# A change to a kernel

A Trainium2 kernel in raw Bass. Each change is traced through the code before it is run; then its result is given, and at the end why.

## The inputs

From the reference program:

~~~python
D_MODEL = 2048
BATCH = 1
SEQ = 256
DEPTH = 2
GRID_W = 64
CTX_LEN = 256
HEAD_DIM = 128
AXIS_DIM = HEAD_DIM // 2
N_Q_HEADS = 8
N_KV_HEADS = 2
ATTN_W = N_Q_HEADS * HEAD_DIM
KV_W = N_KV_HEADS * HEAD_DIM
CONV_W = D_MODEL - ATTN_W
SHORT_K = 3
KV_LO = ATTN_W
KV_HI = ATTN_W + 2 * KV_W
EVEN_IN_W = KV_HI + 3 * CONV_W
HYENA_W = D_MODEL
FILTER_BANDS = 16
FILTER_EMB = 1 + 2 * FILTER_BANDS
FILTER_HIDDEN = 64
FILTER_MOD_SHIFT = 0.05
D_FF = 4 * D_MODEL
ROPE_THETA = 10000.0
Q_BLOCK = 128
EPS = 1e-6
N_EVEN = (DEPTH + 1) // 2
N_ODD = DEPTH // 2
LAST_CTX_READ = ((DEPTH - 1) // 2) * 2
kernel_name = 'hybrid_gqa_shortconv_hyena_dit'
~~~

The reference program's inputs, by name, type and shape:

~~~text
x: float32 [1, 256, 2048]
c: float32 [1, 2048]
ctx: float32 [1, 256, 2048]
c_ctx: float32 [2048]
mod_w: float32 [2, 2048, 12288]
mod_b: float32 [2, 12288]
norm_mix_g: float32 [2, 2048]
norm_ffn_g: float32 [2, 2048]
ffn_w1: float32 [2, 2048, 8192]
ffn_w2: float32 [2, 8192, 2048]
ev_w_in: float32 [1, 2048, 4608]
ev_q_norm: float32 [1, 128]
ev_k_norm: float32 [1, 128]
ev_conv_w: float32 [1, 3, 1024]
ev_w_out: float32 [1, 2048, 2048]
od_w_in: float32 [1, 2048, 6144]
od_conv_w: float32 [1, 3, 6144]
od_conv_b: float32 [1, 6144]
od_f_w1: float32 [1, 33, 64]
od_f_b1: float32 [1, 64]
od_f_freq: float32 [1, 64]
od_f_w2: float32 [1, 64, 64]
od_f_b2: float32 [1, 64]
od_f_w3: float32 [1, 64, 4096]
od_f_decay: float32 [1, 4096]
od_skip: float32 [1, 2048]
od_w_out: float32 [1, 2048, 2048]
final_g: float32 [2048]
~~~

## The kernel

This version passes the check below. Parts that the changes do not touch are left out, as marked.

~~~python
import math
from contextlib import ExitStack
import concourse.bass as bass
import numpy as np
from concourse import mybir
ALU = mybir.AluOpType
ACT = mybir.ActivationFunctionType
AX = mybir.AxisListType
F32 = mybir.dt.float32
F32R = mybir.dt.float32r
ds = bass.ds
P = 128
D_MODEL = 2048
T = 256
NCH = D_MODEL // P
HEAD_DIM = 128
N_Q = 8
N_KV = 2
ATTN_W = N_Q * HEAD_DIM
KV_W = N_KV * HEAD_DIM
CONV_W = D_MODEL - ATTN_W
KV_HI = ATTN_W + 2 * KV_W
D_FF = 4 * D_MODEL
GRID_W = 64
BANDS = 16
FEMB = 1 + 2 * BANDS
FHID = 64
EPS = 1e-6
SCALE = HEAD_DIM ** -0.5
NF = 2 * T
TWO_PI = 2 * math.pi
U_KV = 0
U_Q = 1
U_CONV = 3
U_EVOUT = 9
U_F0 = 13
U_D = 45
U_ODOUT = 57
U_F1 = 61
U_END = 93
START = 8
MU_F0 = 12
MU_D = 32
MU_F1 = 36
EIGHT = [(0, i) for i in range(8)]
def share(n, units, mods):
    return [(c // 8, c % 8) for c in range(n * mods * 8 // units, (n + 1) * mods * 8 // units)]
VEC = {}
NVEC = 0
# ... lines 50 to 54 left out
TAB = {}
NTAB = 0
# ... lines 57 to 59 left out
SCR = 7168
NORM_STEPS = (17, 34, 51, 119, 136, 204)
ROT_INDEX = {0: 0, 2: 1, 3: 2, 4: 3, 5: 4}
TWO_PI_PARTS = (6.28125, 0.0019350051879882812, 3.0199159795074593e-07)
ROUND = 1.5 * 2.0 ** 23
PI_IN = 3.1415925
class Steps:
    def __init__(self, eng, sem):
        self.eng, self.sem, self.base, self.n = eng, sem, 0, 0
    def done(self, ins):
        ins.then_inc(self.sem, 1)
        self.n += 1
        return self.base + self.n
    def wait(self, mark):
        self.eng.wait_ge(self.sem, mark)
    def last(self):
        return self.base + self.n
    def loop(self, count, per, start=0):
        return _StepsLoop(self, count, per, start)
class _StepsLoop:
    def __init__(self, steps, count, per, start):
        self.s, self.count, self.per, self.start = steps, count, per, start
    def __enter__(self):
        s = self.s
        self.base0 = s.base + s.n
        self.cm = s.eng.Fori(self.start, self.start + self.count)
        i = self.cm.__enter__()
        s.base, s.n = (i - self.start) * self.per + self.base0 if self.start else i * self.per + self.base0, 0
        return i
    def __exit__(self, *e):
        s = self.s
        if e[0] is None:
            assert s.n == self.per, (s.n, self.per)
        r = self.cm.__exit__(*e)
        s.base, s.n = self.base0 + self.count * self.per, 0
        return r
def kernel_body(nc, x_in, ctx_in, vec_in, tab_in, fwd_in, rope_in, inv_in, small_in, fw3_in, decay_in,
                    mod_first, mod_rest, ffn_w1, ffn_w2, ev_w_in, ev_w_out, od_w_in, od_w_out, out):
    stack = ExitStack()
    with stack:
        def sb(name, shape, dt=F32):
            return stack.enter_context(nc.sbuf_tensor(name, shape, dt))
        def sem(name):
            return stack.enter_context(nc.semaphore(name))
        x = sb("x", [P, NCH, T])
        act_a = sb("act_a", [P, NCH, 2 * T], F32R)
        act_b = sb("act_b", [P, NCH, 2 * T], F32R)
        w_raw = sb("w_raw", [P, 4, 4 * 512])
        w_hi = sb("w_hi", [P, 2, 4 * 512], F32R)
        w_lo = sb("w_lo", [P, 2, 4 * 512], F32R)
# ... lines 110 to 115 left out
        mv = sb("mv", [P, 192])
# ... lines 117 to 120 left out
        summed = sb("summed", [P, 4, T + 2])
        worked = sb("worked", [P, 4, T])
# ... lines 123 to 125 left out
        acc = [stack.enter_context(nc.psum_tensor(f"acc{i}", [P, 512], F32)) for i in range(4)]
        aux = [stack.enter_context(nc.psum_tensor(f"aux{i}", [P, 512], F32)) for i in range(4)]
        k_dram = nc.dram_tensor("k_freq", [4, P, 4, 512], F32, kind="Internal").ap()
        def v_(name, a=0, n=None):
            o, m = VEC[name]
            return vec[:, o + a:o + a + (m if n is None else n)]
# ... lines 132 to 149 left out
        kT = scr[:, 2048:3072].rearrange("p (g s) -> p g s", g=N_KV)
# ... lines 151 to 153 left out
        vT = scr[:, 5120:6144].rearrange("p (g s) -> p g s", g=N_KV)
# ... lines 155 to 158 left out
        def pair(n):
            return kT[:, :, n * T:n * T + T] if n < 2 else qT[:, 2 * n - 4:2 * n - 2, :]
# ... lines 161 to 167 left out
        def center_of(slot):
            return summed[:, slot, 1:T + 1]
        def V(name):
            return slice(VEC[name][0], VEC[name][0] + 1)
        def x_items(shift):
            return [(x, rstd, gm, lambda k: mv[:, shift + k:shift + k + 1], act_a, k) for k in range(NCH)]
# ... lines 174 to 185 left out
        hi_done = sem("hi_done")
        lo_done = sem("lo_done")
        hi_used = sem("hi_used")
        ws_free = sem("ws_free")
        psum_full = sem("psum_full")
        psum_free = sem("psum_free")
        ctx_full = sem("ctx_full")
        ctx_free = sem("ctx_free")
        dve_s = sem("dve_s")
        act_s = sem("act_s")
        m_steps = sem("m_steps")
        m_pair = sem("m_pair")
        silu_full = sem("silu_full")
# ... lines 199 to 265 left out
            def raw_free(u, kg):
                if kg == 3:
                    sp.wait_ge(row_full, u)
                else:
                    sp.wait_ge(raw_used, u * 3 + (kg - 2))
            def mod_tiles(tiles):
                for mu, i in tiles:
                    if not (isinstance(mu, int) and mu == 0 and i < 2):
                        sp.wait_ge(m_steps, mu * 8 + (i - 1))
                    sp.dma_start(m_raw[:, i % 2, :], mod_rest[ds(mu * 512 + i // 2 * P, P), i % 2 * 1024:i % 2 * 1024 + 1024])\
                        .then_inc(m_landed[i % 2], 16)
# ... lines 277 to 288 left out
            def mods(mu, tiles=EIGHT):
                return [(mu + m, i) for m, i in tiles]
            def mod_block(u, first=False):
                for kg in range(4):
                    if not first:
                        raw_free(u, kg)
                    sp.dma_start(w_raw[:, kg, :].rearrange("p (c n) -> p c n", c=4),
                                 mod_first[kg * 512:kg * 512 + 512, ds(u * 512, 512)]
                                 .rearrange("(c p) n -> p c n", p=P)).then_inc(landed[kg], 16)
# ... lines 298 to 314 left out
            def mlp0(q, u, mu):
                for n in range(8):
                    w, row, col = (ffn_w1, 0, q * 2048) if n < 4 else (ffn_w2, q * 2048, 0)
                    if n:
                        before = mods(mu, share(n - 1, 8, 5))
                    else:
                        before = () if isinstance(q, int) else mods(mu - 5, share(7, 8, 5))
                    unit(u + n, w, row, col + n % 4 * 512, mods(mu, share(n, 8, 5)), before)
            def mlp1(q, u, mod=None):
                unit(u, ffn_w1, D_MODEL, q * 2048, mod(0) if mod else ())
                with sp.Fori(1, 4) as m:
                    unit(u + m, ffn_w1, D_MODEL, q * 2048 + m * 512, mod(m) if mod else (), mod(m - 1) if mod else ())
                unit(u + 4, ffn_w2, q * 2048 + D_FF, 0, (), mod(3) if mod else ())
                with sp.Fori(1, 4) as m:
                    unit(u + m + 4, ffn_w2, q * 2048 + D_FF, m * 512)
# ... lines 330 to 332 left out
            def hyena(j, before):
                for n, col in enumerate((1, 2, 0)):
                    unit(j * 3 + (U_D - 3 + n), od_w_in, 0, j * 512 + (col * D_MODEL - 512),
                         mods(j + (MU_D - 1), share(n, 3, 1)),
                         mods(j + (MU_D - 1), share(n - 1, 3, 1)) if n else before)
# ... lines 338 to 347 left out
                sp.wait_ge(out_ready, 4 * n + 4)
                sp.dma_start(out[:, 4 * n:4 * n + 4, :], scr[:, 1024 * n:1024 * n + 1024]
                             .rearrange("p (k t) -> p k t", k=4)).then_inc(out_stored, 16)
            sp.wait_ge(out_stored, 64)
        @block.tensor
        def _(pe):
            def gemm(u, rhs, ready=None, with_ctx=False, mid=None, first=False, n=T):
                for kg in range(4):
                    pe.wait_ge(hi_done, u * 4 + (kg + 1))
                    if ready is not None:
                        s, base, per = ready
                        pe.wait_ge(s, base + per * 4 * (kg + 1))
                    for part, w_part, parts in (("hi", w_hi, (0, n)), ("lo", w_lo, (0,))):
                        if part == "lo":
                            pe.wait_ge(lo_done, u * 4 + (kg + 1))
                        for ft in range(4):
                            if part == "hi" and kg == 0 and not first:
                                pe.wait_ge(psum_free, u * 4 + (ft - 3))
                            for kc in range(4):
                                k = 4 * kg + kc
                                w = w_part[:, kg % 2, kc * 512 + ft * P:kc * 512 + ft * P + P]
                                for a in parts:
                                    start, stop = k == 0 and part == "hi" and a == 0, k == 15 and part == "lo"
                                    if with_ctx:
                                        mm = pe.matmul(aux[ft][:, 0:n], w, act_b[:, k, a:a + n], start=start, stop=stop)
                                        if stop:
                                            mm.then_inc(ctx_full, 1)
                                    mm = pe.matmul(acc[ft][:, 0:n], w, rhs[:, k, a:a + n], start=start, stop=stop)
                            if part == "lo" and kg == 3:
                                mm.then_inc(psum_full, 1)
                        if part == "hi":
                            mm.then_inc(hi_used, 1)
                        elif kg < 3:
                            mm.then_inc(ws_free, 1)
                    if kg == 1 and mid:
                        mid()
            def norm(n):
                pe.wait_ge(sq_steps, NORM_STEPS[n])
                for tt in range(2):
                    mm = pe.matmul(aux[0][:, tt:tt + 1], sq_sum[:, tt * P:tt * P + P], ones[:, 0:1],
                                   start=True, stop=True)
                mm.then_inc(ms_full, 1)
                pe.wait_ge(diag_ready, n + 1)
                pe.matmul(aux[1][:, 0:T], ones, sq_sum[:, :], start=True, stop=True).then_inc(bc_full, 1)
            pe.wait_ge(small_landed, 16)
            pe.matmul(aux[2][0:FHID, 0:T], feats[:, T:T + FHID], feats[:, 0:T], start=True, stop=True)\
                .then_inc(z_full, 1)
            pe.wait_ge(sin_done, 1)
            pe.matmul(aux[3][0:FHID, 0:T], fw2, mlp_t[:, 2, :], start=True, stop=True).then_inc(z_full, 1)
            pe.wait_ge(sin_done, 3)
            pe.wait_ge(silu_ready, 1)
# ... lines 399 to 412 left out
            def spectrum(j):
                pe.wait_ge(filt_made, j * 2 + 2)
                for r in range(4):
                    for tt in range(2):
                        mm = pe.matmul(aux[r][:, :], fwd_first[:, tt, r * P:r * P + P],
                                       (f_sum if r < 2 else f_dif)[:, tt, :], start=(tt == 0), stop=(tt == 1))
                    mm.then_inc(kf_full, 1)
# ... lines 420 to 429 left out
            def mod_turn(u, tt, first):
                pe.wait_ge(row_copied, u + 1)
                if not first:
                    pe.wait_ge(mc_ready, u - 1)
                for ft in range(4):
                    mm = pe.matmul(acc[2 + tt][:, 2 * ft:2 * ft + 2], rows[:, tt, ft * P:ft * P + P], ident[0:2, 0:2],
                                   start=True, stop=True)
                mm.then_inc(row_turned, 1)
            def startup(j, first=False, rows_made=False):
                for tt in range(2):
                    if not rows_made:
                        mod_rows(j * 2 + tt, tt, first)
                    filters(j, tt, first)
                    mod_turn(j * 2 + tt, tt, first)
                spectrum(j)
# ... lines 445 to 498 left out
            def scores(i):
                h, qt = divmod(i, 2)
                if i >= 2:
                    pe.wait_ge(exp_done, i - 1)
                pe.matmul(aux[i % 2][:, :], qT[:, h, qt * P:qt * P + P], kT[:, h // 4, :],
                          start=True, stop=True).then_inc(s_full, 1)
            def turn(i):
                pe.wait_ge(p_ready, i + 1)
                if i >= 2:
                    pe.wait_ge(pt_copied, i - 1)
                for kc in range(4):
                    mm = pe.transpose(acc[i % 2][:, kc * P:kc * P + P], prob[:, i % 2, kc * P:kc * P + P], ident)
                mm.then_inc(pt_full, 1)
            def mix(h):
                pe.wait_ge(pt_copied, 2 * h + 2)
                if h >= 2:
                    pe.wait_ge(b_made, h - 1)
                for kc in range(4):
                    mm = pe.matmul(acc[2 + h % 2][:, 0:T], vtok[:, h // 4, kc, :], probT[:, h % 2, kc, :],
                                   start=(kc == 0), stop=(kc == 3))
                mm.then_inc(o_full, 1)
# ... lines 520 to 543 left out
            def inverse(j):
                pe.wait_ge(yf_ready, j * 2 + 2)
                for ct in range(4):
                    for r in range(4):
                        mm = pe.matmul(aux[ct // 2][:, ct % 2 * T:ct % 2 * T + T], yf[:, r, ct * P:ct * P + P],
                                       inv[:, r, :], start=(r == 0), stop=(r == 3))
                    mm.then_inc(y_full, 1)
            def turn(j):
                pe.wait_ge(u_ready, j * 4 + 4)
                pe.wait_ge(b_made, j * 4 + 80)
                for tt in range(2):
                    for ft in range(4):
                        mm = pe.transpose(aux[tt][:, ft * P:ft * P + P], u_blk[:, ft, tt * P:tt * P + P], ident)
                    mm.then_inc(ut_full, 1)
            def hyena(j, first=False):
                for n in range(3):
                    gemm(j * 3 + (U_D + n), act_a, (normed, 48, 1),
                         mid=(None if first else (lambda: inverse(j - 1)), None, lambda: turn(j))[n])
                pe.wait_ge(ut_ready, j * 2 + 2)
                for r in range(4):
                    for tt in range(2):
                        mm = pe.matmul(aux[r][:, :], fwd[:, tt, r * P:r * P + P], uT[:, tt, :],
                                       start=(tt == 0), stop=(tt == 1))
                    mm.then_inc(u_full, 1)
# ... lines 568 to 582 left out
        def _(dve):
            own = Steps(dve, dve_s)
            TT, TS, STT = dve.tensor_tensor, dve.tensor_scalar, dve.scalar_tensor_tensor
# ... lines 586 to 594 left out
            def mod_tiles(tiles):
                for mu, i in tiles:
# ... lines 597 to 600 left out
                    if i == 7:
# ... lines 602 to 604 left out
                        TT(mv[:, ds(mu * 4 + 32, 4)], m_part[:, 8:12],
                           vec[:, ds(mu * 4 + (VEC["mod_b"][0] + 32), 4)], ALU.add).then_inc(mv_ready, 1)
            def body(u, fetched, post=None, mod=None, tiles=EIGHT, mid=None, last=False):
                tiles = [] if mod is None else [(mod + m, i) for m, i in tiles]
                part = [tiles[len(tiles) * i // 4:len(tiles) * (i + 1) // 4] for i in range(4)]
                mod_tiles(part[0])
                lo(u, 2)
                if mid:
                    mid()
                mod_tiles(part[1])
                lo(u, 3)
                mod_tiles(part[2])
                if not last:
                    lo(u + 1, 0)
                mod_tiles(part[3])
                fetched()
                if not last:
                    lo(u + 1, 1)
                if post:
                    post()
            def fetch(u, ft, dst):
                dve.wait_ge(psum_full, u * 4 + (ft + 1))
                dve.tensor_copy(dst, acc[ft][:, 0:T]).then_inc(psum_free, 1)
            def center(ft):
                return summed[:, ft, 1:T + 1]
            def low(dst, b):
                for ft in range(4):
                    dve.wait_ge(b_hi, b + (ft + 1))
                    c = dst(ft)
                    TT(act_b[:, c, T:2 * T], worked[:, ft, :], act_b[:, c, 0:T].bitcast(F32), ALU.subtract)\
                        .then_inc(b_made, 1)
            def sums(u):
                for ft in range(4):
                    fetch(u, ft, center(ft))
            def hidden(u, m, b):
                for ft in range(4):
                    dve.wait_ge(psum_free, u * 4 + (ft + 1))
                    STT(out=worked[:, ft, :], in0=center(ft), scalar=0.0, in1=center(ft), op0=ALU.max, op1=ALU.mult)\
                        .then_inc(b_val, 1)
                low(lambda ft: ds(m * 4 + ft, 1), b)
            def clear_squares(n17):
                dve.wait_ge(sq_steps, n17) if not (isinstance(n17, int) and n17 == 0) else None
                dve.memset(sq_sum[:, :], 0.0).then_inc(sq_steps, 1)
            def add_squares(step, sq, slots):
                for i, slot in enumerate(slots):
                    dve.wait_ge(sq_act, sq + (i + 1))
                    dve.wait_ge(sq_steps, step + i)
                    TT(sq_sum[:, :], sq_sum[:, :], worked[:, slot, :], ALU.add).then_inc(sq_steps, 1)
            def residual(u, m, gate, gates=None):
                if gates is not None:
                    dve.wait_ge(mv_ready, gates)
                for ft in range(4):
                    dve.wait_ge(psum_full, u * 4 + (ft + 1))
                    xc = x[:, ds(m * 4 + ft, 1), :].rearrange("p o t -> p (o t)")
                    STT(out=xc, in0=acc[ft][:, 0:T], scalar=mv[:, ds(m * 4 + (gate + ft), 1)], in1=xc,
                        op0=ALU.mult, op1=ALU.add).then_inc(psum_free, 1)
            def x_squares(xu, step):
                add_squares(step, xu * 4 + 32, range(4))
            def root(width, src, n, full, var, rootr, div):
                dve.wait_ge(full, n)
                s = [stat[:, i, 0:width] for i in range(6)]
                TS(s[0], src, 1.0 / div, EPS, ALU.mult, ALU.add).then_inc(var, 1)
                dve.wait_ge(rootr, n if var is var_ready else 1)
                own.wait(own.done(dve.reciprocal(s[2], s[1])))
                own.wait(own.done(TT(s[3], s[2], s[2], ALU.mult)))
                own.wait(own.done(TT(s[4], s[3], s[0], ALU.mult)))
                own.wait(own.done(TS(s[5], s[4], -0.5, 1.5, ALU.mult, ALU.add)))
                own.wait(own.done(TT(s[3], s[2], s[5], ALU.mult)))
            def norm(n):
                root(2, aux[0][:, 0:2], n + 1, ms_full, var_ready, root_ready, D_MODEL)
                for tt in range(2):
                    ins = TS(sq_sum[:, tt * P:tt * P + P], ident, stat[:, 3, tt:tt + 1], None, ALU.mult)
                ins.then_inc(diag_ready, 1)
            def modulate(base, items, n_rstd):
                dve.wait_ge(rstd_ready, n_rstd)
                for i in range(len(items) + 2):
                    if i < len(items):
                        src, r, g, _, dst, k = items[i]
                        if i >= 4:
                            dve.wait_ge(normed, base + i - 3)
                        STT(out=center(i % 4), in0=src[:, k, :], scalar=g[:, k:k + 1], in1=r[:, :],
                            op0=ALU.mult, op1=ALU.mult).then_inc(xn_ready, 1)
                    if i >= 2:
                        _, _, _, shift, dst, k = items[i - 2]
                        dve.wait_ge(nrm_hi, base + i - 1)
                        STT(out=dst[:, k, T:2 * T], in0=center((i - 2) % 4), scalar=shift(k),
                            in1=dst[:, k, 0:T].bitcast(F32), op0=ALU.add, op1=ALU.subtract).then_inc(normed, 1)
            def gain(dst, scale, g):
                own.wait(own.done(STT(out=dst[:, :], in0=scale, scalar=1.0, in1=g, op0=ALU.add, op1=ALU.mult)))
# ... lines 694 to 708 left out
            def first_modulation(u, tt):
                dve.wait_ge(row_turned, u + 1)
                dve.tensor_copy(mc[:, :, ds(u * 4, 4)], acc[2 + tt][:, 0:8].rearrange("p (f s) -> p s f", s=2))\
                    .then_inc(mc_ready, 1)
            def windowed(j, tt):
                dve.wait_ge(win_ready, j * 2 + (tt + 1))
                for i in range(2):
                    mark = own.done(STT(out=filt[:, i, :], in0=win[:, i, :], scalar=0.05, in1=aux[i][:, :],
                                        op0=ALU.add, op1=ALU.mult))
                own.wait(mark)
                own.done(TT(f_sum[:, tt, :], filt[:, 0, :], filt[:, 1, :], ALU.add))
                TT(f_dif[:, tt, :], filt[:, 0, :], filt[:, 1, :], ALU.subtract).then_inc(filt_made, 1)
            def startup(j):
                for tt in range(2):
                    windowed(j, tt)
                    first_modulation(j * 2 + tt, tt)
# ... lines 725 to 740 left out
            own.done(dve.memset(summed[:, :, 0:1], 0.0))
            own.wait(own.done(dve.memset(summed[:, :, T + 1:T + 2], 0.0)))
            lo(0, 0, True)
            lo(0, 1, True)
            modulate(0, ctx_items, 2)
            dve.wait_ge(normed, 32)
            for s in k_stored:
                dve.wait_ge(s, 64)
            def keys_values():
                for ft in range(4):
                    fetch(U_KV, ft, (kT if ft < 2 else vT)[:, ft % 2, 0:T])
                for ft in range(4):
                    dve.wait_ge(ctx_full, ft + 1)
                    dve.tensor_copy((kT if ft < 2 else vT)[:, ft % 2, T:2 * T], aux[ft][:, 0:T])\
                        .then_inc(ctx_free, 1)
            dve.wait_ge(silu_wide, 4)
            body(U_KV, keys_values, mod=0)
            def queries(m):
                for ft in range(4):
                    fetch(m + U_Q, ft, qT[:, ds(m * 4 + ft, 1), :].rearrange("p o t -> p (o t)"))
# ... lines 761 to 765 left out
            def diagonals(n):
                if n >= 2:
                    dve.wait_ge(hbc_full, n - 1)
                for i in range(4):
                    ins = TS(diag[:, n % 2, i * P:i * P + P], ident, stat[:, 3, 4 * n + i:4 * n + i + 1], None, ALU.mult)
                ins.then_inc(hdiag_ready, 1)
            def two(ap):
                return ap.rearrange("p (i t) -> p i t", i=2)
            def rotate(n):
                m = ROT_INDEX[n]
                dve.wait_ge(rot_full, m + 1)
                tmp = two(worked[:, :, :].rearrange("p f t -> p (f t)")[:, m % 2 * 512:m % 2 * 512 + 512])
                own.done(TT(tmp, two(acc[2 + m % 2][:, :]), sin2, ALU.mult))
                own.wait(own.done(TT(pair(n), pair(n), cos2, ALU.mult)))
                TT(pair(n), pair(n), tmp, ALU.add).then_inc(head_ready, 1)
# ... lines 781 to 790 left out
            def largest(i):
                p = i % 2
                dve.wait_ge(s_full, i + 1)
                own.wait(own.done(dve.tensor_reduce(hstat[:, p:p + 1], aux[p][:, :], AX.X, ALU.max)))
                TS(hstat[:, 2 + p:3 + p], hstat[:, p:p + 1], -SCALE, None, ALU.mult).then_inc(negmax_ready, 1)
            def normalize(i):
                p = i % 2
                dve.wait_ge(exp_done, i + 1)
                own.wait(own.done(dve.reciprocal(hstat[:, 6 + p:7 + p], hstat[:, 4 + p:5 + p])))
                TS(prob[:, p, :], prob[:, p, :], hstat[:, 6 + p:7 + p], None, ALU.mult).then_inc(p_ready, 1)
            def head_low(h):
                dve.wait_ge(b_hi, h + 1)
                TT(act_b[:, h, T:2 * T], acc[2 + h % 2][:, 0:T], act_b[:, h, 0:T].bitcast(F32), ALU.subtract)\
                    .then_inc(b_made, 1)
# ... lines 805 to 827 left out
            def gate_c(j):
                for ft in range(4):
                    fetch(j * 3 + U_CONV, ft, c_blk[:, ft, :])
            def conv_u(j):
                u = j * 3 + (U_CONV + 1)
                for ft in range(4):
                    dve.wait_ge(psum_free, u * 4 + (ft + 1))
                    mark = own.done(TT(center(ft), center(ft), c_blk[:, ft, :], ALU.mult))
                own.wait(mark)
                conv(lambda ft: y_blk[:, ft, :], None, lambda k: j * 4 + (VEC["ev_conv"][0] + 8 * k), None)
            def gate_b(j):
                u = j * 3 + (U_CONV + 2)
                own.wait(own.last())
                for ft in range(4):
                    dve.wait_ge(psum_free, u * 4 + (ft + 1))
                    TT(worked[:, ft, :], center(ft), y_blk[:, ft, :], ALU.mult).then_inc(b_val, 1)
                low(lambda ft: ds(j * 4 + (8 + ft), 1), j * 4 + 8)
            with own.loop(2, 16) as j:
                body(j * 3 + U_CONV, lambda: gate_c(j), None, j * 3 + 3)
                body(j * 3 + (U_CONV + 1), lambda: sums(j * 3 + (U_CONV + 1)), lambda: conv_u(j), j * 3 + 4)
                body(j * 3 + (U_CONV + 2), lambda: sums(j * 3 + (U_CONV + 2)), lambda: gate_b(j), j * 3 + 5)
            clear_squares(34)
            dve.wait_ge(mv_ready, 4)
            with own.loop(3, 0) as m:
                body(m + U_EVOUT, lambda: residual(m + U_EVOUT, m, 32), lambda: x_squares(m, m * 4 + 35), m + 9)
            body(U_EVOUT + 3, lambda: residual(U_EVOUT + 3, 3, 32), lambda: x_squares(3, 47))
            def next_input(n, base, layer, shift, g):
                norm(n)
                gain(gm, mv[:, shift + 16:shift + 32], v_(g, 16 * layer, 16))
                modulate(base, x_items(shift), n + 1)
            def mlp0(q, u, mu, xu, step):
                for n in range(8):
                    if n == 4:
                        clear_squares(step)
                    v, tiles = u + n, share(n, 8, 5)
                    if n >= 4:
                        body(v, lambda: residual(v, n - 4, 80, 9 + n),
                             lambda: x_squares(xu + (n - 4), step + (n * 4 - 15)), mu, tiles)
                    else:
                        body(v, lambda: sums(v), lambda: hidden(v, n, q * 16 + (16 + n * 4)), mu, tiles)
            def mlp(q, u, layer, f0, xu, step, mod=None, final=False):
                with own.loop(4, 0) as m:
                    body(u + m, lambda: sums(u + m), lambda: hidden(u + m, m, q * 16 + f0 + m * 4), mod(m) if mod else None)
                clear_squares(step)
                if mod:
                    dve.wait_ge(mv_ready, MU_F1 + 4)
                gate = 80 + 96 * layer
                n = 3 if final else 4
                with own.loop(n, 0) as m:
                    body(u + m + 4, lambda: residual(u + m + 4, m, gate), lambda: x_squares(xu + m, step + m * 4 + 1))
                if final:
                    body(u + 7, lambda: residual(u + 7, 3, gate), lambda: x_squares(xu + 3, step + 13), last=True)
            dve.wait_ge(mv_ready, 12)
            next_input(2, 32, 0, 48, "ffn_g")
            with own.loop(4, 0) as q:
                mlp0(q, q * 8 + U_F0, q * 5 + MU_F0, q * 4 + 4, q * 17 + 51)
            dve.wait_ge(mv_ready, MU_D)
            next_input(3, 48, 1, 96, "mix_g")
            def od_conv(dst, col, j):
                conv(dst, None, lambda k: j * 4 + (VEC["od_conv"][0] + 48 * k + col), j * 4 + (VEC["od_conv_b"][0] + col))
            def load_sums(u):
                dve.wait_ge(psum_free, u * 4 + 4)
            def x1_in(j):
                load_sums(j * 3 + U_D)
                od_conv(lambda ft: u_blk[:, ft, :], 16, j)
            def v_in(j):
                load_sums(j * 3 + (U_D + 1))
                od_conv(lambda ft: worked[:, ft, :], 32, j)
                marks = own.last() - 3
                for ft in range(4):
                    own.wait(marks + ft)
                    TT(u_blk[:, ft, :], u_blk[:, ft, :], worked[:, ft, :], ALU.mult).then_inc(u_ready, 1)
            def x0_in(j):
                load_sums(j * 3 + (U_D + 2))
                od_conv(lambda ft: x0_blk[:, ft, :], 0, j)
# ... lines 903 to 919 left out
            def convolved(j):
                for ct in range(4):
                    dve.wait_ge(y_full, j * 4 + (ct // 2 * 2 + 2))
                    mark = own.done(STT(out=center(ct), in0=u_blk[:, ct, :], scalar=vec[:, ds(j * 4 + (VEC["skip"][0] + ct), 1)],
                                        in1=aux[ct // 2][:, ct % 2 * T:ct % 2 * T + T], op0=ALU.mult, op1=ALU.add))
                for ct in range(4):
                    own.wait(mark - 3 + ct)
                    TT(worked[:, ct, :], center(ct), x0_blk[:, ct, :], ALU.mult).then_inc(b_val, 1)
                low(lambda ft: ds(j * 4 + ft, 1), j * 4 + 80)
            def hyena(j, first=False):
                for n, post in enumerate((x1_in, v_in, x0_in)):
                    body(j * 3 + (U_D + n), lambda: sums(j * 3 + (U_D + n)), lambda: post(j),
                         j + MU_D, share(n, 3, 1),
                         mid=None if n or first else (lambda: convolved(j - 1)))
                product(j)
            hyena(0, True)
            with own.loop(3, 50, 1) as j:
                hyena(j)
            clear_squares(119)
            gate = 96 + 32
            body(U_ODOUT, lambda: residual(U_ODOUT, 0, gate), lambda: x_squares(20, 120), mid=lambda: convolved(3))
            with own.loop(3, 0, 1) as m:
                body(m + U_ODOUT, lambda: residual(m + U_ODOUT, m, gate), lambda: x_squares(m + 20, m * 4 + 120))
            dve.wait_ge(mv_ready, MU_F1)
            next_input(4, 64, 1, 144, "ffn_g")
            mlp(0, U_F1, 1, 96, 24, 136, lambda m: m + MU_F1)
            with own.loop(2, 0, 1) as q:
                mlp(q, q * 8 + U_F1, 1, 96, q * 4 + 24, q * 17 + 136)
            mlp(3, 24 + U_F1, 1, 96, 36, 51 + 136, final=True)
            norm(5)
            dve.wait_ge(rstd_ready, 6)
            for k in range(NCH):
                if k >= 4:
                    dve.wait_ge(out_ready, k - 3)
                TT(center(k % 4), x[:, k, :], rstd[:, :], ALU.mult).then_inc(xn_ready, 1)
        @block.scalar
        def _(act):
            own = Steps(act, act_s)
            def f(out_, in_, func, **kw):
                return act.activation(out_, in_, func, **kw)
            def hi(u, kg, first=False):
                act.wait_ge(landed[kg], u * 16 + (16 * START + 16))
                if not first:
                    act.wait_ge(hi_used, u * 4 + (kg - 1))
                    act.wait_ge(lo_done, u * 4 + (kg - 1))
                f(w_hi[:, kg % 2, :], w_raw[:, kg, :], ACT.Copy).then_inc(hi_done, 1)
            def body(u, evac=None, mid=None, late_mid=None, last=False):
                hi(u, 2)
                if mid:
                    mid()
                hi(u, 3)
                if late_mid:
                    late_mid()
                if not last:
                    hi(u + 1, 0)
                    hi(u + 1, 1)
                if evac:
                    evac()
            def high(dst, val):
                for ft in range(4):
                    act.wait_ge(b_val, val + (ft + 1))
                    f(act_b[:, dst(ft), 0:T], worked[:, ft, :], ACT.Copy).then_inc(b_hi, 1)
            def squares(u, m):
                for ft in range(4):
                    act.wait_ge(psum_free, u * 4 + (ft + 1))
                    f(worked[:, ft, :], x[:, ds(m * 4 + ft, 1), :].rearrange("p o t -> p (o t)"), ACT.Square)\
                        .then_inc(sq_act, 1)
            def norm(n, dst):
                act.wait_ge(var_ready, n + 1)
                f(stat[:, 1, 0:2], stat[:, 0, 0:2], ACT.Sqrt).then_inc(root_ready, 1)
                act.wait_ge(bc_full, n + 1)
                f(dst[:, :], aux[1][:, 0:T], ACT.Copy).then_inc(rstd_ready, 1)
            def modulate(base, items):
                for i, (_, _, _, shift, dst, k) in enumerate(items):
                    act.wait_ge(xn_ready, base + i + 1)
                    f(dst[:, k, 0:T], summed[:, i % 4, 1:T + 1], ACT.Identity, bias=shift(k)).then_inc(nrm_hi, 1)
            def load_w3(j):
                act.dma_start(m_raw[0:FHID, 0, :].rearrange("p (s c) -> p s c", s=2),
                              fw3_in[:, :, ds(j * 512, 512)]).then_inc(w3_landed, 16)
                act.dma_start(m_raw[FHID:FHID + 1, 0, :].rearrange("p (s c) -> p s c", s=2),
                              decay_in[:, :, ds(j * 512, 512)]).then_inc(w3_landed, 16)
            load_w3(0)
            act.wait_ge(consts_in, 48)
# ... lines 1003 to 1039 left out
            for n in range(2):
# ... lines 1041 to 1045 left out
                for k in range(NCH):
                    if k >= 4 or n:
                        act.wait_ge(sq_steps, 17 * n + k - 2 if k >= 4 else 17)
                    f(worked[:, k % 4, :], src[:, k, :], ACT.Square).then_inc(sq_act, 1)
                norm(n, (rstd, sq_sum)[n])
            with own.loop(2, 2, 1) as j:
# ... lines 1052 to 1056 left out
                act.wait_ge(s, 64)
            for i in range(4):
                act.wait_ge(silu_full, i + 1)
                f(wide[:, i * 512:i * 512 + 512], acc[i][:, :], ACT.Copy).then_inc(silu_wide, 1)
            act.dma_start(rope[:, 0:2 * T + P], rope_in).then_inc(rope_landed, 16)
            modulate(0, ctx_items)
            body(U_KV)
            with act.Fori(0, 2) as m:
                body(m + U_Q)
            act.wait_ge(psum_free, 4 * U_CONV)
            for g in range(N_KV):
                act.wait_ge(vt_full, g + 1)
                f(vtok[:, g, :, :].rearrange("p k d -> p (k d)"), acc[g][:, :], ACT.Copy).then_inc(vt_ready, 1)
            for n in range(6):
                if n >= 2:
# ... lines 1072 to 1075 left out
            def exponent(i):
                p = i % 2
                act.wait_ge(negmax_ready, i + 1)
                if i >= 2:
                    act.wait_ge(pt_full, i - 1)
                f(prob[:, p, :], aux[p][:, :], ACT.Exp, bias=hstat[:, 2 + p:3 + p], scale=SCALE,
                  accum_out=hstat[:, 4 + p:5 + p]).then_inc(exp_done, 1)
            def copy_turned(i):
                h, qt = divmod(i, 2)
                act.wait_ge(pt_full, i + 1)
                if h >= 2:
                    act.wait_ge(o_full, h - 1)
                f(probT[:, h % 2, :, qt * P:qt * P + P], acc[i % 2][:, :].rearrange("p (k t) -> p k t", k=4), ACT.Copy)\
                    .then_inc(pt_copied, 1)
            def head_high(h):
                act.wait_ge(o_full, h + 1)
                f(act_b[:, h, 0:T], acc[2 + h % 2][:, 0:T], ACT.Copy).then_inc(b_hi, 1)
            for i in range(2 * N_Q):
                exponent(i)
# ... lines 1095 to 1103 left out
            act.dma_start(scr[:, 1024:2048], fwd_in).then_inc(inv_landed, 16)
            with act.Fori(0, 2) as j:
                body(j * 3 + U_CONV)
                body(j * 3 + (U_CONV + 1))
                body(j * 3 + (U_CONV + 2), lambda: high(lambda ft: ds(j * 4 + (8 + ft), 1), j * 4))
            with act.Fori(0, 4) as m:
                body(m + U_EVOUT, lambda: squares(m + U_EVOUT, m))
            def mlp(q, u, v0, final=False):
                with act.Fori(0, 4) as m:
                    body(u + m, lambda: high(lambda ft: ds(m * 4 + ft, 1), q * 16 + v0 + m * 4))
                with act.Fori(0, 3 if final else 4) as m:
                    body(u + m + 4, lambda: squares(u + m + 4, m))
                if final:
                    body(u + 7, lambda: squares(u + 7, 3), last=True)
            norm(2, rstd)
            modulate(32, x_items(48))
            with act.Fori(0, 4) as q:
                mlp(q, q * 8 + U_F0, 8)
            norm(3, rstd)
            modulate(48, x_items(96))
            def y_high(j):
                high(lambda ft: ds(j * 4 + ft, 1), j * 4 + 72)
            def turned(j):
                for tt in range(2):
                    act.wait_ge(ut_full, j * 2 + (tt + 1))
                    f(uT[:, tt, :], aux[tt][:, :], ACT.Copy).then_inc(ut_ready, 1)
            def hyena(j, first=False):
                for n in range(3):
                    body(j * 3 + (U_D + n), mid=None if n or first else (lambda: y_high(j - 1)),
                         late_mid=(lambda: turned(j)) if n == 2 else None)
                act.dma_start(kf[:, :, :], k_dram[ds(j, 1), :, 0:4:2, :].rearrange("o p r c -> (o p) r c"))\
                    .then_inc(k_landed[0], 16)
                act.wait_ge(u_full, j * 4 + 4)
                act.dma_start(uT[:, :, :], k_dram[ds(j, 1), :, 1:4:2, :].rearrange("o p r c -> (o p) r c"))\
                    .then_inc(k_landed[1], 16)
            hyena(0, True)
            with act.Fori(1, 4) as j:
                hyena(j)
            body(U_ODOUT, lambda: squares(U_ODOUT, 0), mid=lambda: y_high(3))
            with act.Fori(1, 4) as m:
                body(m + U_ODOUT, lambda: squares(m + U_ODOUT, m))
            norm(4, rstd)
            modulate(64, x_items(144))
            with act.Fori(0, 3) as q:
                mlp(q, q * 8 + U_F1, 88)
            mlp(3, 24 + U_F1, 88, final=True)
            norm(5, rstd)
            for k in range(NCH):
                act.wait_ge(xn_ready, 80 + k + 1)
                f(scr[:, k * T:k * T + T], center_of(k % 4), ACT.Copy, scale=v_("final_g", k, 1)).then_inc(out_ready, 1)
def constants():
    f4 = np.float32
# ... lines 1156 to 1186 left out
def kernel(**inputs):
# ... lines 1188 to 1191 left out
    def chunked(a):
        return np.ascontiguousarray(a.reshape(T, NCH, P).transpose(2, 1, 0))
    def columns(a):
        return a.reshape(-1, P).T
# ... lines 1196 to 1224 left out
    args = [nc.dram_tensor(n, a.shape, mybir.dt.from_np(a.dtype), kind="ExternalInput").ap()
            for n, a in arrays.items()]
    args.append(nc.dram_tensor("out", (P, NCH, T), F32, kind="ExternalOutput").ap())
# ... lines 1228 to 1232 left out
~~~

## The check

Each version is built for the chip and then run in the instruction-level simulator with its race detector on. The run must end, and the outputs must be finite and agree with the reference within bounds. A version can fail by a data race, a semaphore race, a deadlock, NaN or inf, wrong values, a read of memory that it has not written, or a refusal by the build. The simulator fills memory that was never written with NaN and refuses most reads of bytes that still belong to an earlier tile.

## Change 1, to the kernel above

~~~diff
--- before.py
+++ after.py
@@ -189,6 +189,9 @@
         ws_free = sem("ws_free")
         psum_full = sem("psum_full")
         psum_free = sem("psum_free")
+        low_copied = sem("low_copied")
+        ctx_copied = sem("ctx_copied")
+        x_done = sem("x_done")
         ctx_full = sem("ctx_full")
         ctx_free = sem("ctx_free")
         dve_s = sem("dve_s")
@@ -351,34 +354,48 @@
             sp.wait_ge(out_stored, 64)
         @block.tensor
         def _(pe):
-            def gemm(u, rhs, ready=None, with_ctx=False, mid=None, first=False, n=T):
+            def gemm(u, rhs, ready=None, with_ctx=False, mid=None, first=False):
+                def high(kg, ft):
+                    if kg == 0 and not first:
+                        pe.wait_ge(psum_free, u * 4 + (ft - 3))
+                    for kc in range(4):
+                        k = 4 * kg + kc
+                        w = w_hi[:, kg % 2, kc * 512 + ft * P:kc * 512 + ft * P + P]
+                        if with_ctx:
+                            pe.matmul(aux[ft][:, :], w, act_b[:, k, :], start=(k == 0), stop=False)
+                        mm = pe.matmul(acc[ft][:, :], w, rhs[:, k, :], start=(k == 0), stop=False)
+                    return mm
+                def low(kg, ft):
+                    for kc in range(4):
+                        k = 4 * kg + kc
+                        w = w_lo[:, kg % 2, kc * 512 + ft * P:kc * 512 + ft * P + P]
+                        if with_ctx:
+                            mm = pe.matmul(aux[ft][:, 0:T], w, act_b[:, k, 0:T], start=False, stop=(k == 15))
+                            if k == 15:
+                                mm.then_inc(ctx_full, 1)
+                        mm = pe.matmul(acc[ft][:, 0:T], w, rhs[:, k, 0:T], start=False, stop=(k == 15))
+                    return mm
                 for kg in range(4):
                     pe.wait_ge(hi_done, u * 4 + (kg + 1))
                     if ready is not None:
                         s, base, per = ready
                         pe.wait_ge(s, base + per * 4 * (kg + 1))
-                    for part, w_part, parts in (("hi", w_hi, (0, n)), ("lo", w_lo, (0,))):
-                        if part == "lo":
-                            pe.wait_ge(lo_done, u * 4 + (kg + 1))
+                    if kg < 3:
                         for ft in range(4):
-                            if part == "hi" and kg == 0 and not first:
-                                pe.wait_ge(psum_free, u * 4 + (ft - 3))
-                            for kc in range(4):
-                                k = 4 * kg + kc
-                                w = w_part[:, kg % 2, kc * 512 + ft * P:kc * 512 + ft * P + P]
-                                for a in parts:
-                                    start, stop = k == 0 and part == "hi" and a == 0, k == 15 and part == "lo"
-                                    if with_ctx:
-                                        mm = pe.matmul(aux[ft][:, 0:n], w, act_b[:, k, a:a + n], start=start, stop=stop)
-                                        if stop:
-                                            mm.then_inc(ctx_full, 1)
-                                    mm = pe.matmul(acc[ft][:, 0:n], w, rhs[:, k, a:a + n], start=start, stop=stop)
-                            if part == "lo" and kg == 3:
-                                mm.then_inc(psum_full, 1)
-                        if part == "hi":
-                            mm.then_inc(hi_used, 1)
-                        elif kg < 3:
-                            mm.then_inc(ws_free, 1)
+                            mm = high(kg, ft)
+                        mm.then_inc(hi_used, 1)
+                        pe.wait_ge(lo_done, u * 4 + (kg + 1))
+                        for ft in range(4):
+                            mm = low(kg, ft)
+                        mm.then_inc(ws_free, 1)
+                    else:
+                        for ft in range(4):
+                            mm = high(kg, ft)
+                            if ft == 3:
+                                mm.then_inc(hi_used, 1)
+                            if ft == 0:
+                                pe.wait_ge(lo_done, u * 4 + (kg + 1))
+                            low(kg, ft).then_inc(psum_full, 1)
                     if kg == 1 and mid:
                         mid()
             def norm(n):
@@ -623,8 +640,8 @@
                 if post:
                     post()
             def fetch(u, ft, dst):
-                dve.wait_ge(psum_full, u * 4 + (ft + 1))
-                dve.tensor_copy(dst, acc[ft][:, 0:T]).then_inc(psum_free, 1)
+                dve.wait_ge(low_copied, u * 4 + (ft + 1))
+                TT(dst, acc[ft][:, 0:T], center(ft), ALU.add).then_inc(psum_free, 1)
             def center(ft):
                 return summed[:, ft, 1:T + 1]
             def low(dst, b):
@@ -650,14 +667,15 @@
                     dve.wait_ge(sq_act, sq + (i + 1))
                     dve.wait_ge(sq_steps, step + i)
                     TT(sq_sum[:, :], sq_sum[:, :], worked[:, slot, :], ALU.add).then_inc(sq_steps, 1)
-            def residual(u, m, gate, gates=None):
+            def residual(u, m, gate, xu, step, gates=None):
                 if gates is not None:
                     dve.wait_ge(mv_ready, gates)
                 for ft in range(4):
-                    dve.wait_ge(psum_full, u * 4 + (ft + 1))
+                    dve.wait_ge(psum_free, u * 4 + (ft + 1))
                     xc = x[:, ds(m * 4 + ft, 1), :].rearrange("p o t -> p (o t)")
-                    STT(out=xc, in0=acc[ft][:, 0:T], scalar=mv[:, ds(m * 4 + (gate + ft), 1)], in1=xc,
-                        op0=ALU.mult, op1=ALU.add).then_inc(psum_free, 1)
+                    STT(out=xc, in0=center(ft), scalar=mv[:, ds(m * 4 + (gate + ft), 1)], in1=xc,
+                        op0=ALU.mult, op1=ALU.add).then_inc(x_done, 1)
+                x_squares(xu, step)
             def x_squares(xu, step):
                 add_squares(step, xu * 4 + 32, range(4))
             def root(width, src, n, full, var, rootr, div):
@@ -750,8 +768,8 @@
                 for ft in range(4):
                     fetch(U_KV, ft, (kT if ft < 2 else vT)[:, ft % 2, 0:T])
                 for ft in range(4):
-                    dve.wait_ge(ctx_full, ft + 1)
-                    dve.tensor_copy((kT if ft < 2 else vT)[:, ft % 2, T:2 * T], aux[ft][:, 0:T])\
+                    dve.wait_ge(ctx_copied, ft + 1)
+                    TT((kT if ft < 2 else vT)[:, ft % 2, T:2 * T], aux[ft][:, 0:T], worked[:, ft, :], ALU.add)\
                         .then_inc(ctx_free, 1)
             dve.wait_ge(silu_wide, 4)
             body(U_KV, keys_values, mod=0)
@@ -849,8 +867,8 @@
             clear_squares(34)
             dve.wait_ge(mv_ready, 4)
             with own.loop(3, 0) as m:
-                body(m + U_EVOUT, lambda: residual(m + U_EVOUT, m, 32), lambda: x_squares(m, m * 4 + 35), m + 9)
-            body(U_EVOUT + 3, lambda: residual(U_EVOUT + 3, 3, 32), lambda: x_squares(3, 47))
+                body(m + U_EVOUT, lambda: sums(m + U_EVOUT), lambda: residual(m + U_EVOUT, m, 32, m, m * 4 + 35), m + 9)
+            body(U_EVOUT + 3, lambda: sums(U_EVOUT + 3), lambda: residual(U_EVOUT + 3, 3, 32, 3, 47))
             def next_input(n, base, layer, shift, g):
                 norm(n)
                 gain(gm, mv[:, shift + 16:shift + 32], v_(g, 16 * layer, 16))
@@ -861,8 +879,8 @@
                         clear_squares(step)
                     v, tiles = u + n, share(n, 8, 5)
                     if n >= 4:
-                        body(v, lambda: residual(v, n - 4, 80, 9 + n),
-                             lambda: x_squares(xu + (n - 4), step + (n * 4 - 15)), mu, tiles)
+                        body(v, lambda: sums(v), lambda: residual(v, n - 4, 80, xu + (n - 4), step + (n * 4 - 15), 9 + n),
+                             mu, tiles)
                     else:
                         body(v, lambda: sums(v), lambda: hidden(v, n, q * 16 + (16 + n * 4)), mu, tiles)
             def mlp(q, u, layer, f0, xu, step, mod=None, final=False):
@@ -874,9 +892,9 @@
                 gate = 80 + 96 * layer
                 n = 3 if final else 4
                 with own.loop(n, 0) as m:
-                    body(u + m + 4, lambda: residual(u + m + 4, m, gate), lambda: x_squares(xu + m, step + m * 4 + 1))
+                    body(u + m + 4, lambda: sums(u + m + 4), lambda: residual(u + m + 4, m, gate, xu + m, step + m * 4 + 1))
                 if final:
-                    body(u + 7, lambda: residual(u + 7, 3, gate), lambda: x_squares(xu + 3, step + 13), last=True)
+                    body(u + 7, lambda: sums(u + 7), lambda: residual(u + 7, 3, gate, xu + 3, step + 13), last=True)
             dve.wait_ge(mv_ready, 12)
             next_input(2, 32, 0, 48, "ffn_g")
             with own.loop(4, 0) as q:
@@ -937,9 +955,9 @@
                 hyena(j)
             clear_squares(119)
             gate = 96 + 32
-            body(U_ODOUT, lambda: residual(U_ODOUT, 0, gate), lambda: x_squares(20, 120), mid=lambda: convolved(3))
+            body(U_ODOUT, lambda: sums(U_ODOUT), lambda: residual(U_ODOUT, 0, gate, 20, 120), mid=lambda: convolved(3))
             with own.loop(3, 0, 1) as m:
-                body(m + U_ODOUT, lambda: residual(m + U_ODOUT, m, gate), lambda: x_squares(m + 20, m * 4 + 120))
+                body(m + U_ODOUT, lambda: sums(m + U_ODOUT), lambda: residual(m + U_ODOUT, m, gate, m + 20, m * 4 + 120))
             dve.wait_ge(mv_ready, MU_F1)
             next_input(4, 64, 1, 144, "ffn_g")
             mlp(0, U_F1, 1, 96, 24, 136, lambda m: m + MU_F1)
@@ -963,6 +981,10 @@
                     act.wait_ge(hi_used, u * 4 + (kg - 1))
                     act.wait_ge(lo_done, u * 4 + (kg - 1))
                 f(w_hi[:, kg % 2, :], w_raw[:, kg, :], ACT.Copy).then_inc(hi_done, 1)
+            def low_halves(u):
+                for ft in range(4):
+                    act.wait_ge(psum_full, u * 4 + (ft + 1))
+                    f(summed[:, ft, 1:T + 1], acc[ft][:, T:2 * T], ACT.Copy).then_inc(low_copied, 1)
             def body(u, evac=None, mid=None, late_mid=None, last=False):
                 hi(u, 2)
                 if mid:
@@ -970,8 +992,12 @@
                 hi(u, 3)
                 if late_mid:
                     late_mid()
+                if last:
+                    act.wait_ge(lo_done, u * 4 + 3)
+                else:
+                    hi(u + 1, 0)
+                low_halves(u)
                 if not last:
-                    hi(u + 1, 0)
                     hi(u + 1, 1)
                 if evac:
                     evac()
@@ -979,9 +1005,9 @@
                 for ft in range(4):
                     act.wait_ge(b_val, val + (ft + 1))
                     f(act_b[:, dst(ft), 0:T], worked[:, ft, :], ACT.Copy).then_inc(b_hi, 1)
-            def squares(u, m):
-                for ft in range(4):
-                    act.wait_ge(psum_free, u * 4 + (ft + 1))
+            def squares(m, xu):
+                for ft in range(4):
+                    act.wait_ge(x_done, xu * 4 + (ft + 1))
                     f(worked[:, ft, :], x[:, ds(m * 4 + ft, 1), :].rearrange("p o t -> p (o t)"), ACT.Square)\
                         .then_inc(sq_act, 1)
             def norm(n, dst):
@@ -1060,7 +1086,11 @@
                 f(wide[:, i * 512:i * 512 + 512], acc[i][:, :], ACT.Copy).then_inc(silu_wide, 1)
             act.dma_start(rope[:, 0:2 * T + P], rope_in).then_inc(rope_landed, 16)
             modulate(0, ctx_items)
-            body(U_KV)
+            def ctx_low_halves():
+                for ft in range(4):
+                    act.wait_ge(ctx_full, ft + 1)
+                    f(worked[:, ft, :], aux[ft][:, T:2 * T], ACT.Copy).then_inc(ctx_copied, 1)
+            body(U_KV, ctx_low_halves)
             with act.Fori(0, 2) as m:
                 body(m + U_Q)
             act.wait_ge(psum_free, 4 * U_CONV)
@@ -1107,18 +1137,18 @@
                 body(j * 3 + (U_CONV + 1))
                 body(j * 3 + (U_CONV + 2), lambda: high(lambda ft: ds(j * 4 + (8 + ft), 1), j * 4))
             with act.Fori(0, 4) as m:
-                body(m + U_EVOUT, lambda: squares(m + U_EVOUT, m))
-            def mlp(q, u, v0, final=False):
+                body(m + U_EVOUT, lambda: squares(m, m))
+            def mlp(q, u, v0, xu, final=False):
                 with act.Fori(0, 4) as m:
                     body(u + m, lambda: high(lambda ft: ds(m * 4 + ft, 1), q * 16 + v0 + m * 4))
                 with act.Fori(0, 3 if final else 4) as m:
-                    body(u + m + 4, lambda: squares(u + m + 4, m))
+                    body(u + m + 4, lambda: squares(m, xu + m))
                 if final:
-                    body(u + 7, lambda: squares(u + 7, 3), last=True)
+                    body(u + 7, lambda: squares(3, xu + 3), last=True)
             norm(2, rstd)
             modulate(32, x_items(48))
             with act.Fori(0, 4) as q:
-                mlp(q, q * 8 + U_F0, 8)
+                mlp(q, q * 8 + U_F0, 8, q * 4 + 4)
             norm(3, rstd)
             modulate(48, x_items(96))
             def y_high(j):
@@ -1139,14 +1169,14 @@
             hyena(0, True)
             with act.Fori(1, 4) as j:
                 hyena(j)
-            body(U_ODOUT, lambda: squares(U_ODOUT, 0), mid=lambda: y_high(3))
+            body(U_ODOUT, lambda: squares(0, 20), mid=lambda: y_high(3))
             with act.Fori(1, 4) as m:
-                body(m + U_ODOUT, lambda: squares(m + U_ODOUT, m))
+                body(m + U_ODOUT, lambda: squares(m, m + 20))
             norm(4, rstd)
             modulate(64, x_items(144))
             with act.Fori(0, 3) as q:
-                mlp(q, q * 8 + U_F1, 88)
-            mlp(3, 24 + U_F1, 88, final=True)
+                mlp(q, q * 8 + U_F1, 88, q * 4 + 24)
+            mlp(3, 24 + U_F1, 88, 36, final=True)
             norm(5, rstd)
             for k in range(NCH):
                 act.wait_ge(xn_ready, 80 + k + 1)
~~~

### Trace

1. Inventory, in diff order.
- Semaphores: `low_copied`, `ctx_copied` and `x_done` are added.
- PE `gemm`: high-weight matmuls now cover 512 columns of `acc[ft]` (and `aux[ft]` with ctx). Low-weight matmuls cover 0:T. At kg 3 high and low interleave per ft. Parameter `n` goes.
- DVE `fetch`: waits `low_copied`, adds `acc[ft][:, 0:T]` and `center(ft)`.
- DVE `residual`: reads `center(ft)`, increments `x_done`, then calls `x_squares`.
- DVE `keys_values`: adds `aux[ft][:, 0:T]` and `worked[:, ft, :]` after `ctx_copied`.
- DVE callers: `sums` becomes the fetch, `residual` the post.
- ACT: `low_halves` copies `acc[ft][:, T:2T]` to `summed`, placed between `hi(u+1,0)` and `hi(u+1,1)`. The last unit gets a `lo_done` wait.
- ACT: `squares(m, xu)` waits `x_done`. `ctx_low_halves` copies `aux[ft][:, T:2T]` to `worked`.

2. Arithmetic. Before, W_hi·hi, W_hi·lo and W_lo·hi all summed in columns 0:T. Now `rhs[:, k, :]` is [hi | lo], so columns 0:T hold W_hi·hi + W_lo·hi and T:2T hold W_hi·lo. ACT copies the second part and `TT(dst, acc[ft][:, 0:T], center(ft), ALU.add)` adds it. The three products all survive, for ctx too.

3. PSUM bits. `start=(k == 0)` on a 512-column matmul clears the bank and writes every column; k=1..15 accumulate, and low adds onto set bits. `start` occurs once per bank. Columns T:2T never get `stop=True`; does a reader need it? The Trainium skill's PSUM page says that on hardware `last_mm` has no observable effect and a synchronised partial-sum read is allowed. The output is 512 fp32, exactly one 2 KiB bank, so it is legal.

4. PE counts per unit. hi_used: kg 0,1,2 and kg 3 at ft 3, four in all. ws_free: three. psum_full: one per ft at kg 3. These equal the old counts. `hi_used` for kg 3 fires on `high(3,3)`, after the last w_hi read; matmuls complete in program order. `low(3, ft)` follows `lo_done` u*4+4, waited at ft 0. `ctx_full` fires on the k=15 low matmul to aux, the last write to that bank: four increments.

5. Deadlock question, u=0. ACT issues hi(0,2), hi(0,3), hi(1,0), which waits hi_used 3 and lo_done 3. PE reaches hi_used 3 at kg 2; DVE's lo(0,2) gives 3. Then low_halves(0) waits psum_full 1..4; PE needs hi_done 4 and lo_done 4, and lo(0,3) needs nothing from low_halves. DVE does lo(1,0) from hi(1,0), issued ahead, then fetches on low_copied. ACT's hi(1,1) waits hi_used 4 and lo_done 4, both reached. DVE's lo(1,1) follows. No cycle.
For ctx, DVE's `ctx_copied` wait precedes lo(1,1). ACT reaches `ctx_low_halves` after hi(1,1), which needs hi_used 4 and lo_done 4. It closes.
A middle unit, u=45: the same with 183 and 184. The last, u=92: `lo_done` 371, then low_halves, with no next hi; `last=True` on DVE also skips lo(93,·).

6. Can ACT overwrite `summed` while DVE still uses the previous unit's sums? low_halves(u) follows `lo_done` u*4+3, either in `hi(u+1,0)` or in the explicit last wait. That is DVE's lo(u,2), issued after post(u-1) in `body`. VectorE is strict FIFO in the skill's account, and its completion increment comes after those earlier reads. This covers `conv_u`, `x1_in`, `v_in`, `x0_in` and `residual`. `conv` and `product` are left out; DVE issues them before that lo.

7. The exception is `mid`: `convolved(j-1)` follows lo(u,2) and uses `center(ct)`. ACT's matching mid is `y_high(j-1)`, waiting `b_val` for four slots; those increments sit on `TT(worked[:, ct, :], center(ct), ...)`, the last center readers. It precedes low_halves(u). For `U_ODOUT`, `mid=lambda: y_high(3)` does the same. Ordered.

8. After `modulate`, is center free? `gemm` of U_D waits normed 48+16=64, after DVE's last STT, so psum_full implies it; the same lo_done wait covers it as well. The other direction, modulate overwriting center after low_halves, is held by DVE's low_copied waits in `sums`. Halo columns 0 and T+1 are untouched.

9. PSUM conflicts. ACT reads `acc[ft]` after psum_full, DVE after low_copied, PE rewrites after psum_free u*4+(ft-3). They are serial per bank. PE may be in acc[1] while ACT reads acc[0]: different banks. Aux goes ctx_full, ctx_copied, ctx_free. Does the wider first write hit older readers of T:2T? The ACT copies into `wide` read whole acc banks before ACT's `modulate(0, ctx_items)`, whose results feed `normed`. The first gemm's ready argument and the attention-to-conv waits are partly left out, but 0:T already needed them.

10. `worked` in `ctx_low_halves`: earlier DVE square reads precede lo(0,2), already awaited by ACT. DVE's readers wait ctx_copied 1..4. Later `rotate` writes come from DVE itself, after its `low_copied` waits in `queries`, which ACT's `lo_done` waits put behind those reads.

11. Residual read after write: `dve.wait_ge(psum_free, u*4+(ft+1))` awaits the in-place TT into center. `mv` gates keep `mv_ready`. Each x_done is followed by an ACT square.
Counts: EVOUT xu 0..3, x_done 1..16. mlp0 q=0: xu 4..7; q=3: 16..19. ODOUT 20..23. F1 q=0: 24, q=3: 36..39, ending at 160. ACT passes m, q*4+4, 20, m+20, q*4+24 and 36, with xu+m inside; they match. `sq_act` thresholds xu*4+32 are unchanged.

12. Is the square circular? DVE residual runs after lo(u+1,1) and waits sq_act; ACT squares runs in evac after hi(u+1,1) and waits x_done, which residual issues for all four ft before `x_squares`. No cycle. Worked slots: the previous x_squares reads come before this x_done in DVE order. `x` reads in the following modulate are ordered through x_done → sq_act → sq_steps.

13. Smaller checks. TT has one PSUM and one SBUF input; in-place elementwise output is same-shape. No `own.done` was added, so loop `per` values 16, 0, 50 stand. low_copied increments once per ft in each unit 0..92 on ACT only. Callers of `gemm` in left-out lines cannot be checked for an `n=` argument; the printed one passes none. `x_squares` is defined before residual is called. Attention's vt copy still waits psum_free 12, now implying ACT's own reads are done.

14. Weighing: no printed line yields a fault. The riskiest new access is ACT writing `summed` in `low_halves` while DVE may hold the previous unit's sums; it is closed by the `lo_done` u*4+3 wait in `hi(u+1, 0)` or the last-unit wait, and by `y_high` for the mid case. The forecast is that the version should pass, with residual doubt over left-out callers and conv code.

Verdict before the run: it passes the check (chance of passing: 86 in 100).

### Result

The version passed the check. It also gave the right result on a Trainium2 chip.

## Why change 1 passed

A near version failed with a data race:

~~~text
RaceCondition: Single-core race (core 0)
READ(summed) without proper synchronization with prior op WRITE(summed) which is DVE instruction #531, but this READ is only synchronized with DVE instructions through #529.
Prior Instruction I-8150 : DVE TensorTensor wait:S[low_copied]>=R[DVE_tmp_8147] out=[dt.float32@summed_set+1:[[1032, 128], [1, 256]]] in=[dt.float32@acc0_set:[[512, 128], [1, 256]], dt.float32@summed_set+1:[[1032, 128], [1, 256]]] op=AluOpType.add  update:S[psum_free]++1
[cut]
~~~

From that version to this one (the hunks that bear on the fault; 3 others are left out):

~~~diff
--- before.py
+++ after.py
@@ -668,8 +668,9 @@
                     dve.wait_ge(sq_steps, step + i)
                     TT(sq_sum[:, :], sq_sum[:, :], worked[:, slot, :], ALU.add).then_inc(sq_steps, 1)
-            def residual(m, gate, xu, step, gates=None):
+            def residual(u, m, gate, xu, step, gates=None):
                 if gates is not None:
                     dve.wait_ge(mv_ready, gates)
                 for ft in range(4):
+                    dve.wait_ge(psum_free, u * 4 + (ft + 1))
                     xc = x[:, ds(m * 4 + ft, 1), :].rearrange("p o t -> p (o t)")
                     STT(out=xc, in0=center(ft), scalar=mv[:, ds(m * 4 + (gate + ft), 1)], in1=xc,
@@ -867,6 +868,6 @@
             dve.wait_ge(mv_ready, 4)
             with own.loop(3, 0) as m:
-                body(m + U_EVOUT, lambda: sums(m + U_EVOUT), lambda: residual(m, 32, m, m * 4 + 35), m + 9)
-            body(U_EVOUT + 3, lambda: sums(U_EVOUT + 3), lambda: residual(3, 32, 3, 47))
+                body(m + U_EVOUT, lambda: sums(m + U_EVOUT), lambda: residual(m + U_EVOUT, m, 32, m, m * 4 + 35), m + 9)
+            body(U_EVOUT + 3, lambda: sums(U_EVOUT + 3), lambda: residual(U_EVOUT + 3, 3, 32, 3, 47))
             def next_input(n, base, layer, shift, g):
                 norm(n)
~~~

The new weak point is `center(ft)`. Inside `sums`, `fetch` rewrites it in place with `TT(dst, acc[ft][:, 0:T], center(ft), ALU.add)`, and `residual` then reads the same bytes on the same engine as `in0=center(ft)`. The line that keeps this right is `dve.wait_ge(psum_free, u * 4 + (ft + 1))`, since that add increments `psum_free` at completion.

The near version had no such wait and no `u` to form its count. Its message names the prior write, DVE #531, reading and writing `summed` with `acc0`. It says the read was synchronized only through #529. The reader is cut; it is likely the first `STT` of `residual`.

The nearest rule is in the Trainium skill's VectorE page: the DRAIN does not make a same-engine read-after-write safe between consecutive DVE ops without a semaphore. The message agrees. Before the change, `residual` read `acc[ft]` directly after `psum_full`, so no DVE write came between.

The other new hazard is ACT's `low_halves(u)` overwriting sums still in use. It is held by `lo_done` at u*4+3, which follows the earlier post work, and by the `b_val` waits in `y_high` for `convolved`. The stale-overwrite case was not run.

The trace in hindsight. The forecast was right. Step 11 decided the point that the near version broke: it names `psum_free` u*4+(ft+1) as awaiting the in-place add into center. Steps 6 and 7 close the cross-engine overwrite, which step 14 ranked above it. Recounted: 183, 184 and 371 as thresholds, 93 ACT bodies, `x_done` ending at 160. Steps 6, 9 and 13 leaned on left-out `lo`, `conv`, `product`, the attention-to-conv waits and other `gemm` callers; the pass settles that these raise no fault in the simulator, and the chip run gave the right result.

To carry over. When an evacuation step is changed to write its sum into SBUF in place and a later instruction of the same Vector queue reads it, check that a wait on the completion increment of the writer or of a later compute instruction of that queue, direct or through another engine's wait and increment, or an explicit drain, stands before that read. Check also that the engine refilling the buffer waits for the previous unit's last reader.
